# A change to a kernel

A Trainium2 kernel in raw Bass. Each change is traced through the code before it is run; then its result is given, and at the end why.

## The inputs

From the reference program:

~~~python
D_MODEL = 1024
BATCH = 1
SEQ = 512
DEPTH = 1
DEC_BATCH = 1
DEC_SEQ = 512
PAST_LEN = 128
MIX_WIDTH = D_MODEL
MLA_WIDTH = MIX_WIDTH // 2
POOL_WIDTH = MIX_WIDTH - MLA_WIDTH
N_HEADS = 8
QK_NOPE_DIM = 64
QK_ROPE_DIM = 32
QK_HEAD_DIM = QK_NOPE_DIM + QK_ROPE_DIM
V_HEAD_DIM = MLA_WIDTH // N_HEADS
Q_LORA_RANK = D_MODEL // 4
KV_LORA_RANK = D_MODEL // 8
ROPE_THETA = 10000.0
Q_BLOCK = 128
POOL_WINDOWS = (2, 4, 8, 16)
N_POOL_GROUPS = len(POOL_WINDOWS)
POOL_GROUP_DIM = POOL_WIDTH // N_POOL_GROUPS
IN_WIDTH = Q_LORA_RANK + KV_LORA_RANK + QK_ROPE_DIM + POOL_WIDTH
D_FF = 2816
CONV_WIDTH = 3
PLE_DIM = 256
EPS = 1e-6
kernel_name = 'hybrid_mla_pool_encoder'
_drawn_inputs = setup_inputs
def setup_inputs(seed: int = 0) -> dict:
    key = jax.random.key(seed)
    ks = jax.random.split(key, 24)
    f32 = jnp.float32
    def nrm(k, shape, fan_in):
        return jax.random.normal(k, shape, f32) * (fan_in ** -0.5)
    def gain(k, shape):
        return 1.0 + 0.05 * jax.random.normal(k, shape, f32)
    L = DEPTH
    return {
        'x_prompt': jax.random.normal(ks[0], (BATCH, SEQ, D_MODEL), f32),
        'x_sample': jax.random.normal(ks[1], (DEC_BATCH, DEC_SEQ, D_MODEL), f32),
        'p_prompt': jax.random.normal(ks[2], (DEPTH, BATCH, SEQ, PLE_DIM), f32),
        'p_sample': jax.random.normal(ks[3], (DEPTH, DEC_BATCH, DEC_SEQ, PLE_DIM), f32),
        'norm1': gain(ks[4], (L, D_MODEL)),
        'w_in': nrm(ks[5], (L, D_MODEL, IN_WIDTH), D_MODEL),
        'q_a_norm': gain(ks[6], (L, Q_LORA_RANK)),
        'w_q_b': nrm(ks[7], (L, Q_LORA_RANK, N_HEADS, QK_HEAD_DIM), Q_LORA_RANK),
        'kv_a_norm': gain(ks[8], (L, KV_LORA_RANK)),
        'w_kv_b': nrm(ks[9], (L, KV_LORA_RANK, N_HEADS, QK_NOPE_DIM + V_HEAD_DIM), KV_LORA_RANK),
        'pool_w': nrm(ks[10], (L, N_POOL_GROUPS, POOL_GROUP_DIM, POOL_GROUP_DIM), POOL_GROUP_DIM),
        'pool_scale': gain(ks[11], (L, POOL_WIDTH)),
        'w_out': nrm(ks[12], (L, MIX_WIDTH, D_MODEL), MIX_WIDTH),
        'norm2': gain(ks[13], (L, D_MODEL)),
        'w_up': nrm(ks[14], (L, D_MODEL, 2 * D_FF), D_MODEL),
        'conv_w': nrm(ks[15], (L, CONV_WIDTH, 2 * D_FF), CONV_WIDTH),
        'conv_b': 0.02 * jax.random.normal(ks[16], (L, 2 * D_FF), f32),
        'w_down': nrm(ks[17], (L, D_FF, D_MODEL), D_FF),
        'norm3': gain(ks[18], (L, D_MODEL)),
        'w_ple_gate': nrm(ks[19], (L, D_MODEL, D_MODEL), D_MODEL),
        'b_ple_gate': 0.02 * jax.random.normal(ks[20], (L, D_MODEL), f32),
        'w_ple_proj': nrm(ks[21], (L, PLE_DIM, D_MODEL), PLE_DIM),
        'final_norm': gain(ks[22], (D_MODEL,)),
    }
def setup_inputs(seed=0):
    import zlib
    import numpy as np
    out = dict(_drawn_inputs(seed))
    spreads = {}
    factors = {'q_a_norm': 8.0,
     'kv_a_norm': 8.0,
     'conv_b': 18.047,
     'norm3': 200.0,
     'b_ple_gate': 200.0,
     'pool_scale': 8.0,
     'norm2': 6.879,
     'p_prompt': 2.794,
     'p_sample': 2.796,
     'w_ple_gate': 3.976,
     'w_ple_proj': 2.785}
    for name, (base, spread) in spreads.items():
        noise = np.random.default_rng([zlib.crc32(name.encode()), seed]).standard_normal(out[name].shape)
        drawn = base * np.exp(spread * noise) if base else spread * noise
        out[name] = __import__('jax').numpy.asarray(drawn.astype(out[name].dtype))
    for name, factor in factors.items():
        out[name] = (out[name] * factor).astype(out[name].dtype)
    return out
~~~

## The kernel

This version passes the check below. Parts that the changes do not touch are left out, as marked.

~~~python
from contextlib import ExitStack
import numpy as np
import concourse.bass as bass
from concourse import mybir
F32 = mybir.dt.float32
F32R = mybir.dt.float32r
ACT = mybir.ActivationFunctionType
ALU = mybir.AluOpType
AX_X = mybir.AxisListType.X
P = 128
D = 1024
S = 512
NSEQ = 2
KT = D // P
TT = S // P
Q_RANK, KV_RANK, ROPE, NOPE, V_DIM, HEADS = 256, 128, 32, 64, 64, 8
HEAD = NOPE + ROPE
POOL_WINDOWS = (2, 4, 8, 16)
PAD = 8
UB = S + 2 * PAD
# ... lines 21 to 29 left out
T_IN, T_POOL, T_ATT, T_OUT = 0, 8, 9, 17
# ... lines 31 to 34 left out
def encoder(nc, x, p_in, w, y, consts):
    with ExitStack() as ctx:
        def sb(name, shape, dt=F32):
            return ctx.enter_context(nc.sbuf_tensor(name, shape, dt))
        def sem(name):
            return ctx.enter_context(nc.semaphore(name))
        par = sb("par", [P, LINE * -(-NPAR // LINE)])
        XT = sb("XT", [P, NSEQ * KT * S])
        XH = sb("XH", [P, NSEQ, KT, S], F32R)
        XL = sb("XL", [P, NSEQ, KT, S], F32R)
        xt = XT[:, :].rearrange("p (s k t) -> p s k t", s=NSEQ, k=KT)
        R = sb("R", [P, NSEQ, S])
        ident = sb("ident", [P, P])
        ones = sb("ones", [P, P])
        WR = sb("WR", [P, 2, KT, P])
        WH = sb("WH", [P, 2, KT, P], F32R)
# ... lines 51 to 57 stand in the diff
            TL = tail.enter_context(nc.sbuf_tensor("TL", [P, 4 * D], F32))
# ... lines 59 to 68 stand in the diff
        tab_q, tab_k = SF[:, 4096:4608], SF[:, 4608:5120]
# ... lines 70 to 79 stand in the diff
        U = SF[:, 0:1028].rearrange("p (s t) -> p s t", s=NSEQ)
        C = SF[:, 1028:2052].rearrange("p (s t) -> p s t", s=NSEQ)
        SG = SF[:, 2052:4100].rearrange("p (f s t) -> p f s t", f=2, s=NSEQ)
        GR = SF[:, 4100:5124].rearrange("p (a t) -> p a t", a=2)
        GH, GL = GHL[:, 0, :, 0, :], GHL[:, 1, :, 0, :]
        sq3 = [SF[:, 2052:2564], SF[:, 2564:3076]]
        ptok = TL[:, 0:2048].rearrange("p (s t d) -> p s t d", s=NSEQ, t=TT)
        PLR = SF[:, 3076:3588].rearrange("p (a k m) -> p a k m", a=2, k=2)
        GZ = SF[:, 3588:4612].rearrange("p (a t) -> p a t", a=2)
        GS = [SF[:, 4612:5124], SF[:, 1540:2052]]
        PLH = WDHL[:, 0].rearrange("p k (a m) -> p a k m", m=P)
        PLL = WDHL[:, 1].rearrange("p k (a m) -> p a k m", m=P)
        PH, PL = CHL[:, 0], CHL[:, 1]
        gain_row = TL[:, 0:D]
        OT = TL[:, D:4 * D].rearrange("p (a d) -> p a d", a=3)
        ps = [ctx.enter_context(nc.psum_tensor(f"ps{b}", [P, 512], F32)) for b in range(8)]
        xt_dram = nc.dram_tensor("xt_scratch", (P, NSEQ * KT * S), F32, kind="Internal").ap()
        g_dram = nc.dram_tensor("g_scratch", (P, FT * NSEQ * S), F32, kind="Internal").ap()
        ident_in, norm1_in, gains_in, taps_in, tabs_in, edge_in, row_in = (sem(n) for n in (
# ... lines 99 to 102 left out
        poolw_in, wq_in, wkv_in = sem("poolw_in"), sem("wq_in"), sem("wkv_in")
        ple_in = [sem(f"ple_in{i}") for i in range(2)]
        p_in_sem = sem("p_tokens_in")
        g_out = [sem(f"g_out{i}") for i in range(2)]
        g_in = [sem(f"g_in{i}") for i in range(2)]
        xt_spilled = [sem(f"xt_spilled{i}") for i in range(2)]
        xt_back = [sem(f"xt_back{i}") for i in range(4)]
        out_done = [sem(f"out_done{i}") for i in range(3)]
        w_hi, w_lo, rot_done = sem("w_hi"), sem("w_lo"), sem("rot_done")
        consts_set, par_tr, par_copied = sem("consts_set"), sem("par_tr"), sem("par_copied")
        x_tr, x_hi, x_split, x_sq = sem("x_tr"), sem("x_hi"), sem("x_split"), sem("x_sq")
        v_ready, col_ready, diag_ready, rb_ready = sem("v_ready"), sem("col_ready"), sem("diag_ready"), sem("rb_ready")
        r_copied, sq_ready, ss_ready = sem("r_copied"), sem("sq_ready"), sem("ss_ready")
        acc_ready, acc_free = sem("acc_ready"), sem("acc_free")
        kr_step, kr_ready, kr_hi, kr_done = sem("kr_step"), sem("kr_ready"), sem("kr_hi"), sem("kr_done")
        c_applied, c_hi, c_lo = sem("c_applied"), sem("c_hi"), sem("c_lo")
        sq_part, pads_zero = sem("sq_part"), sem("pads_zero")
        chain, diff_ready = ([sem(f"{n}{s}") for s in range(NSEQ)] for n in ("window_steps", "diff_ready"))
        d_hi, d_lo, mix_ready, mix_hi, mix_lo = sem("d_hi"), sem("d_lo"), sem("mix_ready"), sem("mix_hi"), sem("mix_lo")
# ... lines 122 to 129 stand in the diff
        x2_hi, x2_lo = sem("x2_hi"), sem("x2_lo")
        up_ready, u_ready, tap1, tap0, conv_done, silu_done, g_ready = (sem(n) for n in (
            "up_ready", "u_ready", "tap1", "tap0", "conv_done", "silu_done", "g_ready"))
        cp_ready, u_pads = sem("cp_ready"), sem("u_pads")
        g_hi, g_lo, dn_tile, dn_ready, dn_free = (sem(n) for n in ("g_hi", "g_lo", "dn_tile", "dn_ready", "dn_free"))
        x3_hi, x3_lo, x3_sq, p_tr_ready, p_hi, p_lo = (sem(n) for n in ("x3_hi", "x3_lo", "x3_sq", "p_tr_ready", "p_hi", "p_lo"))
        pl_hi, pl_lo = sem("pl_hi"), sem("pl_lo")
        gate_ready, ple_ready, gz_ready, sig_ready, gp_ready, x4_ready = (sem(n) for n in (
            "gate_ready", "ple_ready", "gz_ready", "sig_ready", "gp_ready", "x4_ready"))
        f_tr, f_sq, f_sum, f_v, f_r, f_out = (sem(n) for n in ("f_tr", "f_sq", "f_sum", "f_v", "f_r", "f_out"))
        block = ctx.enter_context(nc.Block())
        def slot(n):
            return n % 2
        def f_bank(g):
            return ps[[2, 3, 6, 7, 2, 3, 6, 7, 2, 3, 6, 7, 0, 1, 4, 5][g]]
        def mm3(pe, out, wh, wl, xh, xl, first, last):
# ... lines 146 to 151 stand in the diff
            act.activation(WH[:, slot(n), base:cols, :], WR[:, slot(n), base:cols, :], ACT.Copy).then_inc(w_hi, 1)
        def split_w_lo(dve, n, count, cols=KT, base=0):
            dve.wait_ge(w_hi, count + 1)
            dve.tensor_tensor(WL[:, slot(n), base:cols, :], WR[:, slot(n), base:cols, :],
                              WH[:, slot(n), base:cols, :].bitcast(F32), ALU.subtract).then_inc(w_lo, 1)
        def windows(eng, g, s, steps):
# ... lines 158 to 161 left out
            eng.wait_ge(acc_free, 2 * (7 - g) + s + 1)
            u, mean_u = ub[:, s, :], PD[:, s, g, :]
            cur, lo, hi = u, 0, UB
            for k in range(g + 1):
                left, right = (1, 0) if k == 0 else (1 << (k - 1), 1 << (k - 1))
                lo, hi = lo + left, hi - right
# ... lines 168 to 189 left out
        def _(sp):
            sp.dma_start(ident[:, :], consts["ident"]).then_inc(ident_in, 16)
            cols_in = [320, 256, 0, 128] + [416 + g * P for g in (3, 2, 1, 0)]
            def load_x(s, q):
                cols = slice(q * 2 * P, (q + 1) * 2 * P)
# ... lines 195 to 316 left out
        def _(pe):
# ... lines 318 to 359 left out
            for n in range(1, 8):
                pe.wait_ge(w_lo, n + 1)
                for s in range(NSEQ):
                    if n >= 2:
                        pe.wait_ge(acc_free, 2 * (n - 2) + s + 1)
# ... lines 365 to 379 left out
                    for s in range(NSEQ):
                        ins = sums(6, s)
                    ins.then_inc(ss_ready, 1)
# ... lines 383 to 442 stand in the diff
                        ins = pe.matmul(ps[6][cols, :], VB[:, i % 2, s * TT + k, cols], PT[:, 2 * s + h, k, :],
                                        start=(k == 0), stop=(k == TT - 1))
                if ks[-1] == TT - 1:
                    ins.then_inc(o_ready, 1)
            def mix(q):
# ... lines 448 to 450 left out
                    pe.wait_ge(mix_lo, q - 1)
                ins = mm3(pe, ps[6 + q % 2][:, :], WH[:, slot(T_POOL), 4 + g, :], WL[:, slot(T_POOL), 4 + g, :],
                          XH[:, s, 4 + g, :], XL[:, s, 4 + g, :], True, True)
# ... lines 454 to 497 stand in the diff
            def out_tile(s, i, c, fresh=False, first=False):
                n = T_OUT + s * KT + c
                pe.wait_ge(w_lo, i * 4 + (n + 1))
                if not fresh:
                    pe.wait_ge(x2_ready, i * 4 + (s * KT + c - 3))
# ... lines 503 to 508 stand in the diff
                ins.then_inc(wo_ready, 1)
            pe.wait_ge(qf_ready, 2 * HEADS)
            for m in range(KT):
                out_tile(0, m // 4, m % 4, fresh=m < 4, first=m == 0)
            pe.wait_ge(o_lo, HEADS)
# ... lines 514 to 516 left out
            def up(i, c, fresh=False, seqs=range(NSEQ)):
                n = T_UP + c
                pe.wait_ge(w_lo, i * 4 + (n + 1))
                for s in seqs:
                    if c >= 2:
                        pe.wait_ge(u_ready, i * 8 + 2 * (c - 2) + s + 1)
                    elif not fresh:
# ... lines 524 to 636 left out
        def _(act):
# ... lines 638 to 652 left out
            def squares(s):
                for t in range(TT):
# ... lines 655 to 657 left out
                    act.activation(SF[:, 4096:5120], xtok[s][:, t, :], ACT.Square,
                                   accum_out=col[:, SSX + s * TT + t:SSX + s * TT + t + 1]).then_inc(x_sq, 1)
# ... lines 660 to 676 left out
            for n in range(8):
# ... lines 678 to 683 left out
                if n == 0:
                    copy_r(B_X, 4)
                    copy_r(B_X + 1, 5)
                    for s in range(NSEQ):
                        act.wait_ge(kr_ready, s + 1)
                        for h in range(2):
                            act.activation(KH[NOPE:HEAD, s, h, :], SQ[NOPE:HEAD, s, :], ACT.Copy).then_inc(kr_hi, 1)
# ... lines 691 to 696 left out
                        for s in range(NSEQ):
                            act.wait_ge(c_applied, 2 + 2 * c + s + 1)
                            c_split(c, s)
# ... lines 700 to 713 stand in the diff
                if i >= 2:
                    act.wait_ge(o_ready, 2 * (i - 1))
                act.activation(VB[:, i % 2, s * TT:(s + 1) * TT, :],
# ... lines 717 to 725 stand in the diff
                if t == 0 and i:
# ... lines 727 to 735 stand in the diff
                        exponent(i, u + 2)
# ... lines 737 to 774 stand in the diff
                act.wait_ge(diff_ready[s], 4 - g)
                act.activation(XH[:, s, 4 + g, :], PD[:, s, g, :], ACT.Copy).then_inc(d_hi, 1)
            def mix_split(q):
                g, s = 3 - q // 2, q % 2
                act.wait_ge(mix_ready, q + 1)
                act.activation(XH[:, s, 4 + g, :], ps[6 + q % 2][:, :], ACT.Copy,
# ... lines 781 to 783 left out
            k_split(0, 0)
            q_split(0, 0)
            diff_hi(4)
# ... lines 787 to 793 stand in the diff
            diff_hi(6)
            diff_hi(7)
            for s in range(NSEQ):
# ... lines 797 to 806 stand in the diff
                act.wait_ge(ring_in[slot(n)], more * 8 + 16 * ((n - T_OUT) // 2 + 1))
                split_w_hi(act, n, free, count)
            def x_hi_of(s, m, g, done):
                act.activation(XH[:, s, bass.ds(m, 1), :], xt[:, s, bass.ds(m, 1), :], ACT.Copy,
# ... lines 811 to 906 left out
            def finish(tiles):
                for t in tiles:
                    for h in range(2):
# ... lines 910 to 913 left out
                        act.activation(SQ[:, h, :], f_bank(g)[:, :], ACT.Square,
                                       accum_out=col[:, FS + g:FS + g + 1]).then_inc(f_sq, 1)
# ... lines 916 to 932 left out
        def _(dve):
            def f32(v):
                return v.bitcast(F32)
# ... lines 936 to 978 left out
            for n in range(8):
                if n == 0:
                    split_w_lo(dve, 2, 2)
                    for s in range(NSEQ):
# ... lines 983 to 988 left out
                        dve.tensor_tensor(SQ[NOPE:HEAD, s, :], kr[NOPE:HEAD, :], tab_k[NOPE:HEAD, :], ALU.mult).then_inc(kr_step, 1)
                        dve.wait_ge(kr_step, 2 * s + 2)
                        dve.tensor_tensor(SQ[NOPE:HEAD, s, :], SQ[NOPE:HEAD, s, :], SQT[NOPE:HEAD, :], ALU.add).then_inc(kr_ready, 1)
                    for s in range(NSEQ):
                        for h in range(2):
                            dve.wait_ge(kr_hi, 2 * s + h + 1)
                            dve.tensor_tensor(KL[NOPE:HEAD, s, h, :], SQ[NOPE:HEAD, s, :], f32(KH[NOPE:HEAD, s, h, :]),
                                              ALU.subtract).then_inc(kr_done, 1)
                elif n < 4:
# ... lines 998 to 1000 left out
                    for s in range(NSEQ):
                        times_r(n, s, cs[:, c, s, :])
                        dve.wait_ge(acc_free, 2 * n + s + 1)
                else:
                    if n == 4:
                        dve.wait_ge(xt_spilled[0], 16)
                        dve.wait_ge(pads_zero, 1)
# ... lines 1008 to 1014 stand in the diff
                            dve.wait_ge(diff_ready[s], n - 4)
                        times_r(n, s, ub[:, s, PAD:PAD + S])
                if 0 < n <= T_POOL - 2:
                    split_w_lo(dve, n + 2, n + 2, base=0 if n + 2 < T_POOL else 4)
                if n == 2:
                    dve.wait_ge(ss_ready, 1)
                    mean(col[:, V_COL + 8:V_COL + 16], ps[6][:, 0:8], KV_RANK, v_ready)
# ... lines 1022 to 1024 left out
                if n == 4:
                    for s in range(NSEQ):
                        dve.wait_ge(rb_ready, B_KV + s + 1)
                        dve.scalar_tensor_tensor(cs[:, 2, s, :], cs[:, 2, s, :], par[:, GKV:GKV + 1], ps[4 + s][:, :],
                                                 ALU.mult, ALU.mult).then_inc(c_applied, 1)
                    for s in range(NSEQ):
                        dve.wait_ge(c_hi, s + 1)
                        dve.tensor_tensor(CHL[:, 1, 2, s, :], cs[:, 2, s, :], f32(CHL[:, 0, 2, s, :]), ALU.subtract).then_inc(c_lo, 1)
                    dve.wait_ge(ss_ready, 2)
                    mean(col[:, V_COL + 16:V_COL + 24], ps[6][:, 0:8], Q_RANK, v_ready)
                if n == 5:
                    diagonal(B_Q + 1, 3)
                if n == 6:
                    dve.wait_ge(rb_ready, B_Q + 2)
                    for c in range(2):
                        for s in range(NSEQ):
                            dve.scalar_tensor_tensor(cs[:, c, s, :], cs[:, c, s, :], par[:, GQ + c:GQ + c + 1], ps[4 + s][:, :],
                                                     ALU.mult, ALU.mult).then_inc(c_applied, 1)
                    for c in range(2):
                        for s in range(NSEQ):
                            dve.wait_ge(c_hi, 2 + 2 * c + s + 1)
                            dve.tensor_tensor(CHL[:, 1, c, s, :], cs[:, c, s, :], f32(CHL[:, 0, c, s, :]),
                                              ALU.subtract).then_inc(c_lo, 1)
                if n in (4, 5):
                    chained = windows(dve, 7 - n, 0, chained)
# ... lines 1050 to 1068 stand in the diff
                dve.tensor_tensor(QL[0:HEAD, s, h, :], QF[0:HEAD, j % 2, :], f32(QH[0:HEAD, s, h, :]),
# ... lines 1070 to 1118 stand in the diff
                dve.wait_ge(mix_hi, q + 1)
                dve.scalar_tensor_tensor(XL[:, s, 4 + g, :], ps[6 + q % 2][:, :], par[:, PSC + g:PSC + g + 1],
# ... lines 1121 to 1139 stand in the diff
                dve.wait_ge(hi, count)
                dve.scalar_tensor_tensor(XL[:, s, bass.ds(m, 1), :], xt[:, s, bass.ds(m, 1), :], par[:, bass.ds(g + m, 1)],
                                         f32(XH[:, s, bass.ds(m, 1), :]), ALU.mult, ALU.subtract).then_inc(done, 1)
            for s in range(NSEQ):
                for h in range(2):
                    dve.wait_ge(xt_back[2 * s + h], 16)
                with dve.Fori(0, KT // 4) as i:
                    for c in range(4):
                        k = s * KT + c
                        dve.wait_ge(wo_ready, i * 4 + (k + 1))
                        dve.tensor_tensor(xt[:, s, bass.ds(i * 4 + c, 1), :], xt[:, s, bass.ds(i * 4 + c, 1), :], ps[c][:, :],
                                          ALU.add).then_inc(x2_ready, 1)
                        split_w_lo(dve, T_OUT + k + 2, i * 4 + (T_OUT + k + 2))
# ... lines 1153 to 1263 left out
            def finish(tiles):
# ... lines 1265 to 1271 left out
                for t in tiles:
# ... lines 1273 to 1277 left out
                    for h in range(2):
                        cols = slice(h * S, (h + 1) * S)
# ... lines 1280 to 1305 left out
        def _(pool):
            def rot_columns(n, k):
                q = ROPE // 2
                pool.tensor_scalar(WR[:, slot(n), 0:k, HEAD:HEAD + q], WR[:, slot(n), 0:k, HEAD - q:HEAD], -1.0, 1.0,
                                   ALU.mult, ALU.mult).then_inc(rot_done, 1)
                pool.tensor_copy(WR[:, slot(n), 0:k, HEAD + q:P], WR[:, slot(n), 0:k, NOPE:NOPE + q]).then_inc(rot_done, 1)
# ... lines 1312 to 1324 left out
            for s in range(NSEQ):
# ... lines 1326 to 1329 left out
                pool.tensor_tensor(SQT, cs[:, 1, s, :], cs[:, 1, s, :], ALU.mult).then_inc(sq_part, 1)
                pool.wait_ge(sq_part, 2 * s + 2)
                pool.tensor_tensor(SQ[:, s, :], SQ[:, s, :], SQT, ALU.add).then_inc(sq_ready, 1)
# ... lines 1333 to 1339 left out
            pool.wait_ge(wq_in, 32)
            rot_columns(T_ATT, 4)
            def diff_low(q):
                g, s = 3 - q // 2, q % 2
                pool.wait_ge(d_hi, q + 1)
                pool.tensor_tensor(XL[:, s, 4 + g, :], PD[:, s, g, :], XH[:, s, 4 + g, :].bitcast(F32), ALU.subtract).then_inc(d_lo, 1)
            for q in range(4):
                diff_low(q)
# ... lines 1348 to 1356 stand in the diff
                pool.wait_ge(sq_mul, done)
                pool.tensor_tensor(SQ[:, s, :], SQ[:, s, :], SQT, ALU.add).then_inc(sq_sum, 1)
                pool.wait_ge(sq_sum, done)
            pool.wait_ge(p_tr, 8 * HEADS)
# ... lines 1361 to 1366 left out
            def place_taps(i, first=False):
                if not first:
                    pool.wait_ge(conv_done, i * 8)
                pool.tensor_copy(col[:, CP:CP + 16].rearrange("p (k f) -> p k f", f=2),
                                 par[:, 0:N1].rearrange("p (k f) -> p k f", f=FT)[:, :, bass.ds(i * 2, 2)]).then_inc(cp_ready, 1)
            place_taps(0, first=True)
# ... lines 1373 to 1419 left out
~~~

## The check

Each version is built for the chip and then run in the instruction-level simulator with its race detector on. The run must end, and the outputs must be finite and agree with the reference within bounds. A version can fail by a data race, a semaphore race, a deadlock, NaN or inf, wrong values, a read of memory that it has not written, or a refusal by the build. The simulator fills memory that was never written with NaN and refuses most reads of bytes that still belong to an earlier tile.

## Change 1, to the kernel above

~~~diff
--- before.py
+++ after.py
@@ -51,7 +51,8 @@
         WL = sb("WL", [P, 2, KT, P], F32R)
         diag = sb("diag", [P, TT, P])
         edge = sb("edge", [P, 4, 2 * PAD])
-        V_COL, R_COL, SSX, NB, RS, RC, FS, FV, FR, HALF, CP = 0, 40, 80, 88, 92, 96, 100, 116, 124, 132, 140
+        V_COL, R_COL, SSX, NB, FS, FV, FR, HALF, CP = 0, 40, 80, 88, 100, 116, 124, 132, 140
+        RS, RC = FS, FV
         col = sb("col", [P, LINE * -(-(CP + 32) // LINE)])
         SF = sb("SF", [P, LINE * -(-5124 // LINE)])
         with ExitStack() as tail:
@@ -59,10 +60,11 @@
         GHL = sb("GHL", [P, 2, 2, NSEQ, S], F32R)
         WDHL = sb("WDHL", [P, 2, 2, D], F32R)
         CHL = sb("CHL", [P, 2, 3, NSEQ, S], F32R)
+        RB = sb("RB", [P, S])
         xtok = [v.rearrange("p (a d) -> p a d", a=TT) for v in (SF[:, 0:TT * D], TL[:, :])]
         prow = XT[:, 8192 - 512:8192].rearrange("p (a d) -> p a d", a=4)
         SQ = SF[:, 0:1024].rearrange("p (s t) -> p s t", s=NSEQ)
-        SQT = SF[:, 1028:1540]
+        SQT = SF[:, 1024:1536]
         ub = SF[:, 1540:1540 + 2 * UB].rearrange("p (s t) -> p s t", s=NSEQ)
         w1, w2 = SF[:, 2596:2596 + UB], SF[:, 3124:3124 + UB]
         win = [(w1, w2), (TL[:, D:D + UB], TL[:, 3 * D:3 * D + UB])]
@@ -70,10 +72,11 @@
         PD = XT[:, 0:4096].rearrange("p (s g t) -> p s g t", s=NSEQ, g=4)
         cs = XT[:, 4096:7168].rearrange("p (c s t) -> p c s t", c=3, s=NSEQ)
         PT = XT[:, :].rearrange("p (a k q) -> p a k q", a=4, k=TT)
-        PB = [SF[:, 0:512], SF[:, 512:1024], SF[:, 4608:5120], diag[:, :, :].rearrange("p t q -> p (t q)")]
-        VB = SF[:, 1540:3588].rearrange("p (a k d) -> p a k d", a=2, d=P)
+        PB = [SF[:, 0:512], SF[:, 512:1024], SF[:, 4608:5120]]
+        VB = SF[:, 1536:3584].rearrange("p (a k d) -> p a k d", a=2, d=P)
         QF = R
         QTMP = SQT
+        DR = [SF[:, 3584:4096], diag[:, :, :].rearrange("p t q -> p (t q)")]
         QH, QL = GHL[:, 0], GHL[:, 1]
         KH = WDHL[:, 0].rearrange("p s (h t) -> p s h t", h=2)
         KL = WDHL[:, 1].rearrange("p s (h t) -> p s h t", h=2)
@@ -122,8 +125,9 @@
         q_proj, k_proj, v_proj, v_copied = sem("q_proj"), sem("k_proj"), sem("v_proj"), sem("v_copied")
         q_step, q_rot, qf_ready, q_hi, q_lo = sem("q_step"), sem("q_rot"), sem("qf_ready"), sem("q_hi"), sem("q_lo")
         k_hi, k_lo = sem("k_hi"), sem("k_lo")
-        s_ready, max_ready, exp_done, rc_ready, p_norm = (sem(n) for n in (
-            "s_ready", "max_ready", "exp_done", "rc_ready", "p_norm"))
+        s_ready, max_ready, exp_done, rc_ready, dr_ready = (sem(n) for n in (
+            "s_ready", "max_ready", "exp_done", "rc_ready", "dr_ready"))
+        rr_ready, rr_copied, o_norm = sem("rr_ready"), sem("rr_copied"), sem("o_norm")
         p_tr, pt_ready, o_ready, o_hi, o_lo = (sem(n) for n in ("p_tr", "pt_ready", "o_ready", "o_hi", "o_lo"))
         wo_ready, x2_ready, sq_mul, sq_sum = sem("wo_ready"), sem("x2_ready"), sem("sq_mul"), sem("sq_sum")
         sq_zero = sem("sq_zero")
@@ -146,6 +150,20 @@
             pe.matmul(out, wh, xh, start=first, stop=False)
             pe.matmul(out, wh, xl, start=False, stop=False)
             return pe.matmul(out, wl, xh, start=False, stop=last)
+        def p_buf(v):
+            return PB[v % 3]
+        def s_bank(v):
+            return ps[(2, 3, 1)[v % 3]]
+        def split_kv_hi(act, n, free, count):
+            act.wait_ge(free, count)
+            act.activation(WH[:, slot(n), 0:2, :].rearrange("p c (h d) -> p h c d", h=2),
+                           WR[:, slot(n), 0:2, :].rearrange("p h (c d) -> p h c d", c=2), ACT.Copy).then_inc(w_hi, 1)
+        def split_kv_lo(dve, n, count):
+            dve.wait_ge(w_hi, count + 1)
+            for c in range(2):
+                hi, lo = (v[:, slot(n), c, :].rearrange("p (h d) -> p h d", h=2) for v in (WH, WL))
+                ins = dve.tensor_tensor(lo, WR[:, slot(n), 0:2, c * NOPE:(c + 1) * NOPE], hi.bitcast(F32), ALU.subtract)
+            ins.then_inc(w_lo, 1)
         def split_w_hi(act, n, free, count, cols=KT, base=0):
             if free is not None:
                 act.wait_ge(free, count)
@@ -383,60 +401,71 @@
                 if n == 5:
                     pe.wait_ge(c_applied, 2)
                     spread(B_Q, 4)
-            def project(i, j, first=False):
+            def project_q(i, j, free, count):
                 s, h = divmod(j, 2)
                 if j == 0:
-                    pe.wait_ge(w_lo, i * 2 + (T_ATT + 2))
-                if not first:
-                    pe.wait_ge(qf_ready, i * 4 + j)
-                    pe.wait_ge(k_lo, i * 4 + j)
+                    pe.wait_ge(w_lo, i * 2 + (T_ATT + 1))
+                pe.wait_ge(free, count)
                 for k in range(2):
                     ins = mm3(pe, ps[0][:, :], WH[:, slot(T_ATT), 2 * k + h, :], WL[:, slot(T_ATT), 2 * k + h, :],
                               CHL[:, 0, k, s, :], CHL[:, 1, k, s, :], k == 0, k == 1)
                 ins.then_inc(q_proj, 1)
-                ins = mm3(pe, ps[1][:, :], WH[:, slot(T_ATT + 1), h, :], WL[:, slot(T_ATT + 1), h, :],
+            def project_k(i, s, free, count):
+                if s == 0:
+                    pe.wait_ge(w_lo, i * 2 + (T_ATT + 2))
+                pe.wait_ge(free, count)
+                bank = 0 if i or s else 1
+                ins = mm3(pe, ps[bank][:, :], WH[:, slot(T_ATT + 1), 0, :], WL[:, slot(T_ATT + 1), 0, :],
                           CHL[:, 0, 2, s, :], CHL[:, 1, 2, s, :], True, True)
                 ins.then_inc(k_proj, 1)
             def values(i, s):
                 bank = 7 if i else 4 + s
-                if i:
-                    pe.wait_ge(v_copied, i * 2 + s)
+                if i and s:
+                    pe.wait_ge(v_copied, i * 2 + 1)
+                elif i:
+                    pe.wait_ge(rr_copied, i * 2 - 1)
                 for t in range(TT):
                     tok = slice(t * P, (t + 1) * P)
                     o = ps[bank][:, t * P:(t + 1) * P]
-                    vh = WH[:, slot(T_ATT + 1), 0:2, NOPE:P]
-                    vl = WL[:, slot(T_ATT + 1), 0:2, NOPE:P]
+                    vh = WH[:, slot(T_ATT + 1), 1, :]
+                    vl = WL[:, slot(T_ATT + 1), 1, :]
                     pe.matmul(o, CHL[:, 0, 2, s, tok], vh, start=True, stop=False)
                     pe.matmul(o, CHL[:, 0, 2, s, tok], vl, start=False, stop=False)
                     ins = pe.matmul(o, CHL[:, 1, 2, s, tok], vh, start=False, stop=True)
                 ins.then_inc(v_proj, 1)
-            def scores(i, u, first=False):
+            def scores(i, u):
                 j, t = divmod(u, TT)
                 s, h = divmod(j, 2)
                 if t == 0:
                     pe.wait_ge(q_lo, i * 4 + j + 1)
                     pe.wait_ge(k_lo, i * 4 + j + 1)
-                if not first:
-                    pe.wait_ge(exp_done, i * 16 + u - 1)
+                if i * 16 + u >= 3:
+                    pe.wait_ge(exp_done, i * 16 + u - 2)
                 tok = slice(t * P, (t + 1) * P)
-                ins = mm3(pe, ps[2 + u % 2][:, :], QH[0:HEAD, s, h, tok], QL[0:HEAD, s, h, tok],
+                ins = mm3(pe, s_bank(i * 16 + u)[:, :], QH[0:HEAD, s, h, tok], QL[0:HEAD, s, h, tok],
                           KH[0:HEAD, s, h, :], KL[0:HEAD, s, h, :], True, True)
                 ins.then_inc(s_ready, 1)
             def turn(i, u):
-                pe.wait_ge(p_norm, i * 16 + u + 1)
+                pe.wait_ge(exp_done, i * 16 + u + 1)
                 if i == 0 and u < 2:
                     pe.wait_ge(v_copied, u + 1)
                 else:
                     pe.wait_ge(pt_ready, i * 16 + u - 1)
                 for k in range(TT):
-                    ins = pe.transpose(ps[4 + u % 2][:, k * P:(k + 1) * P], PB[u % 4][:, k * P:(k + 1) * P], ident[:, :])
+                    ins = pe.transpose(ps[4 + u % 2][:, k * P:(k + 1) * P], p_buf(i * 16 + u)[:, k * P:(k + 1) * P], ident[:, :])
                 ins.then_inc(p_tr, 1)
             def weigh(i, s, ks):
                 if ks[0] == 0:
+                    pe.wait_ge(dr_ready, i * 2 + s + 1)
+                    if i or s:
+                        pe.wait_ge(rr_copied, i * 2 + s)
+                    pe.wait_ge(v_copied, i * 2 + s + 1 + (s and i < HEADS // 2 - 1) * 2)
+                    for h in range(2):
+                        ins = pe.matmul(ps[7][h * V_DIM:(h + 1) * V_DIM, :], ones[:, 0:V_DIM], DR[h], start=True, stop=True)
+                    ins.then_inc(rr_ready, 1)
                     pe.wait_ge(pt_ready, i * 16 + 8 * (s + 1))
-                    pe.wait_ge(v_copied, i * 2 + s + 1)
                     if i or s:
-                        pe.wait_ge(o_lo, i * 2 + s)
+                        pe.wait_ge(o_norm, i * 2 + s)
                 for k in ks:
                     for h in range(2):
                         cols = slice(h * V_DIM, (h + 1) * V_DIM)
@@ -454,44 +483,60 @@
                 ins.then_inc(mix_ready, 1)
             def pair(i, last):
                 for u in range(4 * TT):
-                    if u % TT == 1:
-                        if u // TT < 2:
-                            project(i, u // TT + 2)
-                        elif not last:
-                            project(i + 1, u // TT - 2)
                     turn(i, u)
                     if u + 3 < 4 * TT:
                         scores(i, u + 3)
                     elif not last:
                         scores(i + 1, u + 3 - 4 * TT)
-                    if i and u in (2, 3, 4, 6):
-                        weigh(i - 1, 1, [(2, 3, 4, 6).index(u)])
-                    if u in (10, 11, 12, 14):
-                        weigh(i, 0, [(10, 11, 12, 14).index(u)])
                     if u == 0 and i:
                         values(i, 1)
-                    if u == 15 and not last:
-                        values(i + 1, 0)
+                    if u == 1 and i:
+                        project_q(i, 3, k_lo, i * 4 + 4)
+                    elif u == 1:
+                        project_q(i, 3, qf_ready, 3)
+                    if u == 3 and i:
+                        weigh(i - 1, 1, (0, 1))
+                    if u == 6 and i:
+                        weigh(i - 1, 1, (2, 3))
+                    if u == 10:
+                        weigh(i, 0, (0, 1))
+                    if u == 14:
+                        weigh(i, 0, (2, 3))
+                    if not last:
+                        if u == 5:
+                            project_q(i + 1, 0, qf_ready, i * 4 + 4)
+                        if u == 7:
+                            project_k(i + 1, 0, qf_ready, i * 4 + 5)
+                        if u == 9:
+                            project_q(i + 1, 1, k_lo, i * 4 + 6)
+                        if u == 12:
+                            values(i + 1, 0)
+                        if u == 13:
+                            project_q(i + 1, 2, qf_ready, i * 4 + 6)
+                        if u == 15:
+                            project_k(i + 1, 1, qf_ready, i * 4 + 7)
             pe.wait_ge(c_lo, 6)
             pe.wait_ge(kr_done, 4)
-            pe.wait_ge(acc_free, 14)
             pe.wait_ge(v_ready, 3)
-            project(0, 0, first=True)
+            project_q(0, 0, acc_free, 14)
+            project_k(0, 0, acc_free, 14)
             mix(0)
             mix(1)
-            project(0, 1)
+            project_q(0, 1, qf_ready, 1)
             mix(2)
             mix(3)
             for s in range(NSEQ):
                 values(0, s)
             mix(4)
             mix(5)
+            project_k(0, 1, qf_ready, 2)
             pe.wait_ge(acc_free, 16)
-            scores(0, 0, first=True)
-            scores(0, 1, first=True)
+            scores(0, 0)
+            scores(0, 1)
             scores(0, 2)
             mix(6)
             mix(7)
+            project_q(0, 2, k_lo, 4)
             pe.wait_ge(mix_lo, 8)
             for i in range(HEADS // 2):
                 pair(i, i == HEADS // 2 - 1)
@@ -503,6 +548,7 @@
                 for e, k in enumerate([4, 5, 6, 7, 0, 1, 2, 3]):
                     if first and k == 0:
                         weigh(HEADS // 2 - 1, 1, range(TT))
+                    if first and k == 3:
                         pe.wait_ge(o_lo, HEADS - 1)
                     ins = mm3(pe, ps[c][:, :], WH[:, slot(n), k, :], WL[:, slot(n), k, :],
                               XH[:, s, k, :], XL[:, s, k, :], e == 0, e == KT - 1)
@@ -700,14 +746,19 @@
             act.wait_ge(rot_done, 4)
             split_w_hi(act, T_ATT, acc_ready, 16, cols=4)
             act.wait_ge(wkv_in, 16)
-            split_w_hi(act, T_ATT + 1, acc_ready, 16, cols=2)
-            def k_split(i, j):
-                s, h = divmod(j, 2)
-                act.wait_ge(k_proj, i * 4 + j + 1)
-                act.activation(KH[0:NOPE, s, h, :], ps[1][0:NOPE, :], ACT.Copy).then_inc(k_hi, 1)
+            split_kv_hi(act, T_ATT + 1, acc_ready, 16)
+            def k_split(i, s):
+                act.wait_ge(k_proj, i * 2 + s + 1)
+                if i:
+                    act.wait_ge(s_ready, i * 16 - 16 + 8 * (s + 1))
+                bank = 0 if i or s else 1
+                for h in range(2):
+                    act.activation(KH[0:NOPE, s, h, :], ps[bank][h * NOPE:(h + 1) * NOPE, :], ACT.Copy).then_inc(k_hi, 1)
             def q_split(i, j):
                 s, h = divmod(j, 2)
                 act.wait_ge(q_rot, i * 4 + j + 1)
+                if i:
+                    act.wait_ge(s_ready, i * 16 - 16 + 4 * (j + 1))
                 act.activation(QH[0:HEAD, s, h, :], QF[0:HEAD, j % 2, :], ACT.Copy).then_inc(q_hi, 1)
             def values(i, s):
                 act.wait_ge(v_proj, i * 2 + s + 1)
@@ -717,9 +768,11 @@
                                ps[7 if i else 4 + s][:, :].rearrange("p (k d) -> p k d", k=TT), ACT.Copy).then_inc(v_copied, 1)
             def exponent(i, u):
                 act.wait_ge(max_ready, i * 16 + u + 1)
-                act.activation(PB[u % 4], ps[2 + u % 2][:, :], ACT.Exp,
+                if i and u % 8 == 0:
+                    act.wait_ge(rc_ready, i * 2 - 1 + u // 8)
+                act.activation(p_buf(i * 16 + u), s_bank(i * 16 + u)[:, :], ACT.Exp,
                                bias=col[:, NB + u % 4:NB + u % 4 + 1],
-                               accum_out=col[:, RS + u % 4:RS + u % 4 + 1]).then_inc(exp_done, 1)
+                               accum_out=col[:, RS + u:RS + u + 1]).then_inc(exp_done, 1)
             def turned(i, u):
                 j, t = divmod(u, TT)
                 act.wait_ge(p_tr, i * 16 + u + 1)
@@ -727,9 +780,14 @@
                     act.wait_ge(o_ready, 2 * (i - 1) + j // 2 + 1)
                 act.activation(PT[:, j, :, t * P:(t + 1) * P],
                                ps[4 + u % 2][:, :].rearrange("p (k q) -> p k q", k=TT), ACT.Copy).then_inc(pt_ready, 1)
+            def row_scale(i, s):
+                act.wait_ge(rr_ready, i * 2 + s + 1)
+                if i or s:
+                    act.wait_ge(o_lo, i * 2 + s)
+                act.activation(RB[:, :], ps[7][:, :], ACT.Copy).then_inc(rr_copied, 1)
             def output(i, s):
-                act.wait_ge(o_ready, i * 2 + s + 1)
-                act.activation(XH[:, s, i, :], ps[6][:, :], ACT.Copy).then_inc(o_hi, 1)
+                act.wait_ge(o_norm, i * 2 + s + 1)
+                act.activation(XH[:, s, i, :], RB[:, :], ACT.Copy).then_inc(o_hi, 1)
             def pair(i, last):
                 for u in range(4 * TT):
                     if u + 2 < 4 * TT:
@@ -737,38 +795,48 @@
                     elif not last:
                         exponent(i + 1, u + 2 - 4 * TT)
                     turned(i, u)
-                    if u % TT == 2:
-                        if u // TT < 2:
-                            k_split(i, u // TT + 2)
-                        elif not last:
-                            k_split(i + 1, u // TT - 2)
-                    if u % TT == 3:
-                        if u // TT < 2:
-                            q_split(i, u // TT + 2)
-                        elif not last:
-                            q_split(i + 1, u // TT - 2)
-                    if u == 1 and i:
-                        values(i, 1)
-                    if u == 0 and i:
-                        values(i, 0)
-                    if u == 7 and i:
-                        output(i - 1, 1)
-                    if u == 15:
-                        output(i, 0)
-                    if u == 6:
+                    if i:
+                        if u == 0:
+                            k_split(i, 1)
+                        if u == 1:
+                            output(i - 1, 0)
+                            values(i, 1)
+                        if u == 4:
+                            row_scale(i - 1, 1)
+                        if u == 9:
+                            output(i - 1, 1)
+                    if u == 2:
                         if last:
                             act.wait_ge(ring_in[slot(T_OUT)], 16)
                         else:
                             act.wait_ge(rot_done, i * 2 + 6)
                         split_w_hi(act, T_ATT, q_proj, i * 4 + 4, cols=KT if last else 4)
-                    if u == 7:
+                    if u == 3:
+                        q_split(i, 3)
+                    if u == 4:
+                        act.wait_ge(v_proj, i * 2 + 2)
                         if last:
                             act.wait_ge(ring_in[slot(T_OUT + 1)], 16)
+                            split_w_hi(act, T_ATT + 1, k_proj, i * 2 + 2)
                         else:
                             act.wait_ge(wkv_in, i * 16 + 32)
-                        act.wait_ge(v_proj, i * 2 + 2)
-                        split_w_hi(act, T_ATT + 1, k_proj, i * 4 + 4, cols=KT if last else 2)
+                            split_kv_hi(act, T_ATT + 1, k_proj, i * 2 + 2)
+                    if u == 11:
+                        row_scale(i, 0)
+                    if not last:
+                        if u == 7:
+                            q_split(i + 1, 0)
+                        if u == 8:
+                            k_split(i + 1, 0)
+                        if u == 11:
+                            q_split(i + 1, 1)
+                        if u == 13:
+                            values(i + 1, 0)
+                        if u == 15:
+                            q_split(i + 1, 2)
                 if last:
+                    output(i, 0)
+                    row_scale(i, 1)
                     output(i, 1)
             def diff_hi(q):
                 g, s = 3 - q // 2, q % 2
@@ -787,7 +855,6 @@
             diff_hi(5)
             mix_split(0)
             mix_split(1)
-            k_split(0, 1)
             q_split(0, 1)
             mix_split(2)
             mix_split(3)
@@ -797,10 +864,12 @@
                 values(0, s)
             mix_split(4)
             mix_split(5)
+            k_split(0, 1)
             exponent(0, 0)
             exponent(0, 1)
             mix_split(6)
             mix_split(7)
+            q_split(0, 2)
             for i in range(HEADS // 2):
                 pair(i, i == HEADS // 2 - 1)
             def ring_hi(n, more, free, count):
@@ -1008,7 +1077,7 @@
                         dve.wait_ge(edge_in, 16)
                     if n == 7:
                         split_w_lo(dve, T_ATT, T_ATT, cols=4)
-                        split_w_lo(dve, T_ATT + 1, T_ATT + 1, cols=2)
+                        split_kv_lo(dve, T_ATT + 1, T_ATT + 1)
                         chained = windows(dve, 1, 0, chained)
                     for s in range(NSEQ):
                         if n > 4:
@@ -1050,19 +1119,25 @@
                 if n == 4:
                     diagonal(B_Q, 3)
             def rotate(i, j):
-                dve.wait_ge(q_proj, i * 4 + j + 1)
-                if i or j:
-                    dve.wait_ge(q_rot, i * 4 + j)
+                n = i * 4 + j
+                dve.wait_ge(q_proj, n + 1)
+                if n >= 2:
+                    dve.wait_ge(q_lo, n - 1)
                 dve.tensor_tensor(QF[0:HEAD, j % 2, :], ps[0][0:HEAD, :], tab_q[0:HEAD, :], ALU.mult).then_inc(q_step, 1)
+                if n:
+                    dve.wait_ge(q_rot, n)
                 dve.tensor_tensor(QTMP[NOPE:HEAD, :], ps[0][HEAD:P, :], tab_q[HEAD:P, :], ALU.mult).then_inc(qf_ready, 1)
-                dve.wait_ge(q_step, i * 4 + j + 1)
-                dve.wait_ge(qf_ready, i * 4 + j + 1)
+            def add_turned(j):
+                dve.wait_ge(q_step, j + 1)
+                dve.wait_ge(qf_ready, j + 1)
                 dve.tensor_tensor(QF[NOPE:HEAD, j % 2, :], QF[NOPE:HEAD, j % 2, :], QTMP[NOPE:HEAD, :],
                                   ALU.add).then_inc(q_rot, 1)
-            def k_low(i, j):
-                s, h = divmod(j, 2)
-                dve.wait_ge(k_hi, i * 4 + j + 1)
-                dve.tensor_tensor(KL[0:NOPE, s, h, :], ps[1][0:NOPE, :], f32(KH[0:NOPE, s, h, :]), ALU.subtract).then_inc(k_lo, 1)
+            def k_low(i, s):
+                bank = 0 if i or s else 1
+                for h in range(2):
+                    dve.wait_ge(k_hi, i * 4 + 2 * s + h + 1)
+                    dve.tensor_tensor(KL[0:NOPE, s, h, :], ps[bank][h * NOPE:(h + 1) * NOPE, :], f32(KH[0:NOPE, s, h, :]),
+                                      ALU.subtract).then_inc(k_lo, 1)
             def q_low(i, j):
                 s, h = divmod(j, 2)
                 dve.wait_ge(q_hi, i * 4 + j + 1)
@@ -1070,49 +1145,69 @@
                                   ALU.subtract).then_inc(q_lo, 1)
             def maximum(i, u):
                 dve.wait_ge(s_ready, i * 16 + u + 1)
-                dve.tensor_reduce(col[:, NB + u % 4:NB + u % 4 + 1], ps[2 + u % 2][:, :], AX_X, ALU.max,
+                dve.tensor_reduce(col[:, NB + u % 4:NB + u % 4 + 1], s_bank(i * 16 + u)[:, :], AX_X, ALU.max,
                                   negate=True).then_inc(max_ready, 1)
-            def normalise(i, u):
-                dve.wait_ge(exp_done, i * 16 + u + 1)
-                dve.reciprocal(col[:, RC + u % 4:RC + u % 4 + 1], col[:, RS + u % 4:RS + u % 4 + 1]).then_inc(rc_ready, 1)
-                dve.wait_ge(rc_ready, i * 16 + u + 1)
-                dve.tensor_scalar(PB[u % 4], PB[u % 4], col[:, RC + u % 4:RC + u % 4 + 1], None,
-                                  ALU.mult).then_inc(p_norm, 1)
+            def inverse(i, s):
+                dve.wait_ge(exp_done, i * 16 + 8 * (s + 1))
+                if i:
+                    dve.wait_ge(dr_ready, i * 2 + s - 1)
+                dve.reciprocal(col[:, RC + 8 * s:RC + 8 * s + 8], col[:, RS + 8 * s:RS + 8 * s + 8]).then_inc(rc_ready, 1)
+            def scale_rows(i, s):
+                dve.wait_ge(o_ready, i * 2 + s + 1)
+                dve.wait_ge(rr_copied, i * 2 + s + 1)
+                dve.tensor_tensor(RB[:, :], ps[6][:, :], RB[:, :], ALU.mult).then_inc(o_norm, 1)
             def output(i, s):
                 dve.wait_ge(o_hi, i * 2 + s + 1)
-                dve.tensor_tensor(XL[:, s, i, :], ps[6][:, :], f32(XH[:, s, i, :]), ALU.subtract).then_inc(o_lo, 1)
+                dve.tensor_tensor(XL[:, s, i, :], RB[:, :], f32(XH[:, s, i, :]), ALU.subtract).then_inc(o_lo, 1)
             def pair(i, last):
                 for u in range(4 * TT):
-                    normalise(i, u)
                     if u + 2 < 4 * TT:
                         maximum(i, u + 2)
                     elif not last:
                         maximum(i + 1, u + 2 - 4 * TT)
-                    if u % TT == 0:
-                        if u // TT < 3:
-                            q_low(i, u // TT + 1)
-                        elif not last:
+                    if u == 0:
+                        q_low(i, 2)
+                    if i:
+                        if u == 1:
+                            k_low(i, 1)
+                        if u == 2:
+                            output(i - 1, 0)
+                        if u == 7:
+                            scale_rows(i - 1, 1)
+                        if u == 10:
+                            output(i - 1, 1)
+                    if u == 2:
+                        rotate(i, 3)
+                    if u == 3:
+                        split_w_lo(dve, T_ATT, i * 2 + (T_ATT + 2), cols=KT if last else 4)
+                    if u == 4:
+                        q_low(i, 3)
+                    if u == 5:
+                        if last:
+                            split_w_lo(dve, T_ATT + 1, i * 2 + (T_ATT + 3))
+                        else:
+                            split_kv_lo(dve, T_ATT + 1, i * 2 + (T_ATT + 3))
+                    if u == 7:
+                        inverse(i, 0)
+                    if u == 15:
+                        scale_rows(i, 0)
+                        inverse(i, 1)
+                    if not last:
+                        if u == 6:
+                            rotate(i + 1, 0)
+                        if u == 8:
+                            k_low(i + 1, 0)
+                        if u == 9:
                             q_low(i + 1, 0)
-                    if u % TT == 2:
-                        if u // TT < 2:
-                            rotate(i, u // TT + 2)
-                        elif not last:
-                            rotate(i + 1, u // TT - 2)
-                    if u % TT == 3:
-                        if u // TT < 2:
-                            k_low(i, u // TT + 2)
-                        elif not last:
-                            k_low(i + 1, u // TT - 2)
-                    if u == 8 and i:
-                        output(i - 1, 1)
-                    if u == 0 and i:
-                        output(i - 1, 0)
-                    if u == 7:
-                        split_w_lo(dve, T_ATT, i * 2 + (T_ATT + 2), cols=KT if last else 4)
-                    if u == 8:
-                        split_w_lo(dve, T_ATT + 1, i * 2 + (T_ATT + 3), cols=KT if last else 2)
+                        if u == 10:
+                            rotate(i + 1, 1)
+                        if u == 12:
+                            q_low(i + 1, 1)
+                        if u == 14:
+                            rotate(i + 1, 2)
                 if last:
                     output(i, 0)
+                    scale_rows(i, 1)
                     output(i, 1)
             def mix_low(q):
                 g, s = 3 - q // 2, q % 2
@@ -1121,19 +1216,24 @@
                                          f32(XH[:, s, 4 + g, :]), ALU.mult, ALU.subtract).then_inc(mix_lo, 1)
             dve.wait_ge(acc_free, 16)
             rotate(0, 0)
+            add_turned(0)
             k_low(0, 0)
             q_low(0, 0)
             mix_low(0)
             mix_low(1)
             rotate(0, 1)
-            k_low(0, 1)
+            add_turned(1)
             windows(dve, 0, 0, chained)
+            q_low(0, 1)
             for q in range(2, 6):
                 mix_low(q)
+            k_low(0, 1)
             maximum(0, 0)
             maximum(0, 1)
             mix_low(6)
             mix_low(7)
+            rotate(0, 2)
+            add_turned(2)
             for i in range(HEADS // 2):
                 pair(i, i == HEADS // 2 - 1)
             def x_lo_of(s, m, g, hi, count, done):
@@ -1348,9 +1448,34 @@
             windows(pool, 0, 1, chained)
             for q in range(4, 8):
                 diff_low(q)
-            for i in range(1, HEADS // 2):
-                pool.wait_ge(wq_in, i * 32 + 32)
-                rot_columns(T_ATT, 4)
+            def add_turned(n):
+                pool.wait_ge(q_step, n + 1)
+                pool.wait_ge(qf_ready, n + 1)
+                pool.tensor_tensor(QF[NOPE:HEAD, n % 2, :], QF[NOPE:HEAD, n % 2, :], QTMP[NOPE:HEAD, :],
+                                   ALU.add).then_inc(q_rot, 1)
+            def row_diagonals(i, s):
+                pool.wait_ge(rc_ready, i * 2 + s + 1)
+                if i or s:
+                    pool.wait_ge(rr_ready, i * 2 + s)
+                for h in range(2):
+                    for t in range(TT):
+                        c = RC + 8 * s + 4 * h + t
+                        ins = pool.tensor_scalar(DR[h][:, t * P:(t + 1) * P], ident[:, :], col[:, c:c + 1], 1.0,
+                                                 ALU.mult, ALU.mult)
+                ins.then_inc(dr_ready, 1)
+            for i in range(HEADS // 2):
+                last = i == HEADS // 2 - 1
+                if not last:
+                    pool.wait_ge(wq_in, i * 32 + 64)
+                    rot_columns(T_ATT, 4)
+                add_turned(i * 4 + 3)
+                if not last:
+                    add_turned(i * 4 + 4)
+                row_diagonals(i, 0)
+                if not last:
+                    add_turned(i * 4 + 5)
+                    add_turned(i * 4 + 6)
+                row_diagonals(i, 1)
             def squares(s, m, ready, count, done):
                 pool.wait_ge(ready, count)
                 pool.tensor_tensor(SQT, xt[:, s, bass.ds(m, 1), :], xt[:, s, bass.ds(m, 1), :], ALU.mult).then_inc(sq_mul, 1)
~~~

### Trace

1. Hunks in order.
- `col`: `RS, RC = FS, FV`, so RS is columns 100..115 and RC is 116..131.
- New `RB` [P, 512] fp32. `SQT` moves to SF 1024:1536.
- `PB` has three buffers, `VB` moves to 1536:3584, `DR` is SF 3584:4096 and `diag`.
- Semaphores: `p_norm` goes; `dr_ready`, `rr_ready`, `rr_copied`, `o_norm` come.
- Helpers `p_buf`, `s_bank` (banks 2, 3, 1), `split_kv_hi`, `split_kv_lo`.
- PE: `project_q`, `project_k` (ps[0]; ps[1] once), `values`, `scores`, `turn`, `weigh` with a ones×DR matmul into ps[7]; new schedule; in `out_tile` the `o_lo` wait moves to k == 3.
- ACT: `k_split` per sequence, `exponent`, `row_scale`, `output` from RB; new schedule.
- DVE: `rotate`/`add_turned`, `k_low`, `inverse`, `scale_rows`, `output`; new schedule.
- Pool: `add_turned`, `row_diagonals`.

2. Space. RB adds 2 KiB per partition. Sum in bytes: XT, XH, XL 98304; R 4096; ident, ones 1024; WR, WH, WL 24576; diag 2048; SF about 20500; TL 16384; GHL 16384; WDHL 16384; CHL 24576. TL is allocated inside `with ExitStack() as tail`, so GHL follows a freed TL. Without TL the sum is about 207900, plus edge 256, col about 700 and RB 2048, about 210900. The Trainium skill (SBUF — State Buffer) gives about 208 KiB usable, about 212,800 bytes. That leaves about 1,900 bytes for `par` and padding. `NPAR` and `LINE` are left out; `place_taps` copies 16 values as k × 2 from `par[:, 0:N1]`, which suggests 8 × FT columns, 704 bytes if FT is 22, plus gains. A fit is likely, though the exact total cannot be formed.

3. Operands. `k_low` reads `ps[bank][64:128]` with KH at partitions 0:64: one PSUM and one SBUF input, the form `rotate` uses with a shifted output. Here the two inputs start on different partitions; the Trainium skill (VectorE: DVE Perf Modes) says the compiler compares start partitions of SBUF inputs only, and one SBUF input exists. `scale_rows` has one PSUM input. Pool touches QF, QTMP, DR, ident, col, all SBUF. The ones matmul writes 64 partitions × 512 columns, one bank.

4. ps[0] chain. Pair i: `project_q(i,3)` waits `k_lo` 4i+4 (k_low(i,1) done); q(i+1,0) waits `qf_ready` 4i+4; k(i+1,0) waits 4i+5; q(i+1,1) waits `k_lo` 4i+6; q(i+1,2) waits `qf_ready` 4i+6; k(i+1,1) waits 4i+7. Each names the previous reader. `qf_ready` comes from the second multiply of `rotate`, the same single guard the old `project` used; the first multiply stands ahead on DVE's FIFO queue. The prologue chain q0, q1, k(0,1), q2, q3 uses qf 1, qf 2, `k_lo` 4, qf 3. The counts agree.

5. Score banks. v = 16i+u, bank by v%3, wait `exp_done` v−2, which is exponent v−3 done; that exponent waited on `max_ready`. scores(0,2) writes ps[1], last read by `k_low(0,0)`; scores(0,0) waited `k_lo` 1 only, but `project_k(0,1)`... waits `qf_ready` 2, and `rotate(0,1)` stands behind `k_low(0,0)` on DVE, whose `mix_low` waits lie between. Does that order the h=1 read? `qf_ready` 2 is a later DVE instruction's completion, which covers the earlier read on the FIFO queue. KL h=1 implies `k_hi` 2, so ACT's read is covered too.

6. P buffers. exponent v writes PB[v%3], last read by turn(v−3). ACT at step u issues exponent(u+2) after turned(u−1), which waited `p_tr` ≥ u, that is turn(u−1) = turn(v−3). Ordered. NB[u%4]: maximum v waits `s_ready` v+1, implying exponent v−3 done, hence v−4's bias read.

7. RS and RC. exponent(i,0) waits `rc_ready` 2i−1 = inverse(i−1,0); exponent(i,8) waits 2i = inverse(i−1,1). `inverse(i,s)` waits `dr_ready` 2i+s−1, the diagonals of (i−1,s). RC ends at 131, below HALF at 132. Closed.

8. ps[7] is shared by values and the row sums. PE order: weigh(i,0) at u=10, values(i+1,0) at 12, values(i+1,1) at next 0, weigh(i,1) at next 3. values(i+1,0) waits `rr_copied` 2i+1, row_scale(i,0). values(·,1) waits `v_copied` 2i+1. weigh(i−1,1) waits `v_copied` 2(i−1)+2+2 = 2i+2, the copy of values(i,1); for i−1=3 the term is 0 and gives 8. weigh(i,0) waits `rr_copied` 2i and `v_copied` 2i+1. At i=0 ps[7] last held mix 7; `pe.wait_ge(mix_lo, 8)` precedes the pairs.

9. RB chain. row_scale n waits `o_lo` n, scale_rows waits `rr_copied`, ACT output waits `o_norm`, DVE output waits `o_hi`. ps[6] is rewritten after `o_norm` n. DR: rewritten after `rr_ready` n. `dr_ready` rides only the last of eight Pool writes; each Q7 core handles its own partitions in order, so the last completion covers them. DR[1] is `diag`, last read by `spread(B_Q+1)` long before; DR[0] overlaps w2 (3124:3652), used by DVE's own earlier `windows`.

10. QF and QTMP. rotate n waits `q_lo` n−1 (QF[n%2] last read by q_low n−2) and `q_rot` n before QTMP. Pool's add waits `q_step`, `qf_ready` n+1. `q_rot` takes increments 1..3 from DVE and then from Pool; Pool's first follows `q_step` 4, after those three, so every wait value has one possible source.

11. WH/WL reuse. `split_w_hi(T_ATT)` at u=2 waits `q_proj` 4i+4; KV split waits `v_proj` and `k_proj` 2i+2. The SP waits for reloading WR are left out; `w_lo` counts are unchanged.

12. Deadlock test, pair i ≥ 1. ACT u=0: `k_split(i,1)` waits `k_proj` 2i+2 (PE u=15) and `s_ready` 16i. PE u=1: scores(i,4) needs `q_lo` 4i+2, `k_lo` 4i+2, both earlier; then project_q needs k_low(i,1) at DVE u=1, after maximum(i,3), issued at PE u=0. ACT u=1 output(i−1,0) needs scale_rows at DVE u=15. ACT u=2 needs `rot_done` and `q_proj`; Pool rotates first. PE u=3 weigh needs `dr_ready` 2i: Pool runs rot_columns, add_turned(4i+3)... row_diagonals(i−1,1) precedes these and needs inverse(i−1,1). DVE u=7: maximum(i,9), then scale_rows(i−1,1) needs PE u=6. PE u=7 project_k needs rotate at DVE u=6. turned(i,8) needs `o_ready` 2i, given at PE u=6. PE u=10 needs row_diagonals(i,0), after add_turned(4i+4) and inverse at DVE u=7, needing exponent 7 (ACT u=5). DVE u=8 k_low needs ACT u=8, which needs turn(8); PE reaches it after u=7. PE u=9 scores(12) needs q_low(i,3), long done. ACT u=15 q_split needs rotate at DVE u=14 and Pool. No cycle appears.

13. VB. values(i,s) copy waits `o_ready` 2(i−1) for i ≥ 2, covering both weighs of i−2. The first copies cover 1536:2560, over `ub`; ACT's `diff_hi(7)` precedes them. SQT does not overlap VB, ending at 1536.

14. Tail. `out_tile` uses ps[0..3]; ps[1] is now a score bank, as ps[2], ps[3] were. v=62 uses index 2, ps[1]. Tile m=0 writes ps[0] behind `qf_ready` 16; its weigh waits `pt_ready` 64 before m=1 writes ps[1]. For m=0, k=0..2 read XH[:,0,k], written by output(k,0); the wait `o_lo` 7 comes at k=3. Are k=0..2 covered? The weigh waits `o_norm` 7, after output(2,0) on DVE. Yes. XH[:,0,3] needs `o_lo` 7.

15. Values. Row sums: ones^T × diagonal blocks gives 1/sum per query column, DR[h] column t·128+q from RS index 8s+4h+t = u. This matches ps[6] rows h·64. KV repack puts K of both heads in c=0 and V in c=1, consistent in hi and lo.

16. No certain fault was found. The riskiest new access is ps[7] shared between `values` and the row sums, closed by the `v_copied` and `rr_copied` waits; the tight SBUF total and unseen SP waits remain. The forecast is a pass.

Verdict before the run: it passes the check (chance of passing: 66 in 100).

### Result

The version failed with a data race.

~~~text
RaceCondition: Serialization hazard (Pool instruction with Q7 core 4 reading SBUF partitions 64-79 then Pool instruction with Q7 core 0 reading SBUF partitions 64-79): the earlier instruction is Pool instruction #64 and engine Pool is only synchronized with Pool instructions through #62 when the current instruction issues; two Q7 cores both reading, or both writing, the same 16 SBUF partitions at the same time can corrupt data and hang the Pool engine (seen on trn2 hardware). Make the Pool engine wait for the earlier instruction's completion before it issues the current one.
Earlier instruction:
I-7184 :  PL TensorCopy out=[dt.float32@WR_set+1136:[[2048, 128], [128, 4], [1, 16]]] in=[dt.float32@WR_set+1088:[[2048, 128], [128, 4], [1, 16]]]  update:S[rot_done]++1
Current instruction:
I-7187 :  PL TensorTensor wait:S[qf_ready]>=4 out=[dt.float32@R_set+66048:[[1024, 32], [1, 512]]] in=[dt.float32@R_set+66048:[[1024, 32], [1, 512]], dt.float32@SF_set+329728:[[5136, 32], [1, 512]]] op=AluOpType.add  update:S[q_rot]++1
~~~

## Trying a fix

The message sets Pool #64, the second copy of `rot_columns`, against the following `add_turned`. The copy starts at partition 0, so core 4 reads 64-79. The add on `QF[NOPE:HEAD]` starts at 64, so core 0 reads 64-79. Its waits on `q_step` and `qf_ready` cover Pool only through #62. Change 1 moved this add to Pool without a completion wait. The same slip stands at `add_turned` before `row_diagonals`, whose `rc_ready` wait need not imply the latest add, and at diagonals before an add, also in the last pair, where no rotation intervenes. A repair must wait on Pool completion at each change of start partition: `rot_done` 2i+6, `q_rot` 4i+5 and 4i+7 capped at 16, `dr_ready` 2i+1, and `dr_ready` 6 in the last pair.

~~~diff
--- before.py
+++ after.py
@@ -1455,4 +1455,5 @@
                                    ALU.add).then_inc(q_rot, 1)
             def row_diagonals(i, s):
+                pool.wait_ge(q_rot, min(i * 4 + 5 + 2 * s, 2 * HEADS))
                 pool.wait_ge(rc_ready, i * 2 + s + 1)
                 if i or s:
@@ -1469,4 +1470,7 @@
                     pool.wait_ge(wq_in, i * 32 + 64)
                     rot_columns(T_ATT, 4)
+                    pool.wait_ge(rot_done, i * 2 + 6)
+                else:
+                    pool.wait_ge(dr_ready, i * 2)
                 add_turned(i * 4 + 3)
                 if not last:
@@ -1474,4 +1478,5 @@
                 row_diagonals(i, 0)
                 if not last:
+                    pool.wait_ge(dr_ready, i * 2 + 1)
                     add_turned(i * 4 + 5)
                     add_turned(i * 4 + 6)
~~~

Every passage between Pool work starting at partition 0 and the adds starting at 64 now has a completion wait, so the cores cannot meet on 64-95. Each new wait names increments of instructions Pool has already issued, or for `q_rot` also the three earlier DVE additions, so no cycle is added. The counts agree with ACT's `rot_done` wait. The remaining risk is a second fault elsewhere in the large change, hidden until now; a pass is more likely than not. Chance of passing: 77 in 100.

The patched version passed the check.

The run confirms that the added waits clear the race and that no other fault shows in this check; it was not run on a chip. It cures the fault, but no hunk was tested alone. The try's "must wait" at "each change of start partition" asks too much in the last pair: there `q_low(3, 3)` already puts `q_rot` 16 before `inverse(3, 0)`, so no slip stands between the add and `row_diagonals(3, 0)`. That `rot_done` stands at 4 before the loop rests partly on left-out lines; ACT's printed wait for `rot_done` 4 agrees with it. What goes is overlap between neighbouring Pool instructions at the waits that were needed.

## Why change 1 failed

The Trainium skill (GPSIMD Engine Reference) says consecutive Pool instructions are no barrier between the Q7 cores. The cores of a Pool compute instruction are counted from its operand's start partition, so two instructions with different starts can put different cores on the same 16 partitions, even when their tensors differ. In the passing kernel the add on `QF[NOPE:HEAD]` ran on DVE. The hazard is real on trn2.

The trace in hindsight. Steps 3, 10 and 12 passed over the fault. Step 3 said "Pool touches QF, QTMP, DR, ident, col, all SBUF" and checked only the memory space. For the add, step 10 checked only the waits on DVE: "Pool's add waits `q_step`, `qf_ready` n+1". Step 12 noted "Pool rotates first" for deadlock alone. No step compared the start partition of the add with those of its Pool neighbours.

Step 9's "each Q7 core handles its own partitions in order" speaks of the `DR` writes, which all start at partition 0, and is not at fault there. No step asked whether it holds between operands that start at different partitions.

Step 5's closing of the h=1 read through `qf_ready` 2 holds. The trace named no fault at all, and step 16's forecast of a pass was wrong. Step 16 also took `ps[7]` for the riskiest new access, where the access that failed was Pool's add; the patch that passed added only waits on Pool.

To carry over. When an op moves to GpSimd, compare the start partitions of its operands with those of the GpSimd instructions before and after it that cover some of the same partitions, even in other tensors. Here core 0 served partitions 64-79 for the slice 64:96, and core 4 served them for the 128-partition neighbour.
